# A change to a kernel

A Trainium2 kernel in raw Bass. Each change is traced through the code before it is run; then its result is given, and at the end why.

## The inputs

From the reference program:

~~~python
D_MODEL = 1024
BATCH = 1
SEQ = 256
DEPTH = 1
D_SSD = D_MODEL
SSD_HEAD_DIM = 64
N_SSD_HEADS = D_SSD // SSD_HEAD_DIM
N_GROUPS = 2
HEADS_PER_GROUP = N_SSD_HEADS // N_GROUPS
D_STATE = 128
SSD_CONV = 4
CHUNK = 128
D_XBC = D_SSD + 2 * N_GROUPS * D_STATE
D_SC = D_MODEL
SC_GROUP_DIM = 64
N_SC_GROUPS = D_SC // SC_GROUP_DIM
SC_CONV = 3
D_MIX = D_SSD + D_SC
PROJ_SPLITS = (D_SSD, D_SSD + D_XBC, D_SSD + D_XBC + N_SSD_HEADS,
               D_SSD + D_XBC + N_SSD_HEADS + D_SC, D_SSD + D_XBC + N_SSD_HEADS + 2 * D_SC)
PROJ_DIM = D_SSD + D_XBC + N_SSD_HEADS + 3 * D_SC
N_EXPERTS = 32
TOP_K = 4
EXPERT_FF = D_MODEL
SWIGLU_LIMIT = 7.0
SWIGLU_ALPHA = 1.702
EXPERT_BLOCK = 256
EPS = 1e-5
kernel_name = 'hybrid_ssd_shortconv_moe'
_drawn_inputs = setup_inputs
def setup_inputs(seed: int = 0) -> dict:
    key = jax.random.key(seed)
    ks = jax.random.split(key, 20)
    L, D, E, F = DEPTH, D_MODEL, N_EXPERTS, EXPERT_FF
    nrm = jax.random.normal
    x = nrm(ks[0], (BATCH, SEQ, D), jnp.float32)
    norm1_w = 1.0 + 0.02 * nrm(ks[1], (L, D), jnp.float32)
    col_scale = jnp.ones((PROJ_DIM,), jnp.float32).at[PROJ_SPLITS[1]:PROJ_SPLITS[2]].set(0.1)
    w_in = nrm(ks[2], (L, D, PROJ_DIM), jnp.float32) * (D ** -0.5) * col_scale
    ssd_conv_w = nrm(ks[3], (L, SSD_CONV, D_XBC), jnp.float32) * (SSD_CONV ** -0.5)
    ssd_conv_b = 0.02 * nrm(ks[4], (L, D_XBC), jnp.float32)
    dt0 = jnp.exp(jax.random.uniform(ks[5], (L, N_SSD_HEADS), jnp.float32,
                                     math.log(1e-3), math.log(1e-1)))
    dt_bias = dt0 + jnp.log(-jnp.expm1(-dt0))
    a_log = jnp.log(jax.random.uniform(ks[6], (L, N_SSD_HEADS), jnp.float32, 1.0, 16.0))
    d_skip = 1.0 + 0.1 * nrm(ks[7], (L, N_SSD_HEADS), jnp.float32)
    ssd_norm_w = 1.0 + 0.02 * nrm(ks[8], (L, D_SSD), jnp.float32)
    sc_conv_w = nrm(ks[9], (L, SC_CONV, D_SC), jnp.float32) * (SC_CONV ** -0.5)
    sc_norm_w = 1.0 + 0.02 * nrm(ks[10], (L, D_SC), jnp.float32)
    w_out = nrm(ks[11], (L, D_MIX, D), jnp.float32) * (D_MIX ** -0.5)
    norm2_w = 1.0 + 0.02 * nrm(ks[12], (L, D), jnp.float32)
    w_router = nrm(ks[13], (L, D, E), jnp.float32) * (D ** -0.5)
    b_router = 0.01 * nrm(ks[14], (L, E), jnp.float32)
    w_gate_up = nrm(ks[15], (L, E, D, 2 * F), jnp.float32) * (D ** -0.5)
    b_gate_up = 0.01 * nrm(ks[16], (L, E, 2 * F), jnp.float32)
    w_down = nrm(ks[17], (L, E, F, D), jnp.float32) * (F ** -0.5)
    b_down = 0.01 * nrm(ks[18], (L, E, D), jnp.float32)
    final_norm_w = 1.0 + 0.02 * nrm(ks[19], (D,), jnp.float32)
    return {'x': x, 'norm1_w': norm1_w, 'w_in': w_in, 'ssd_conv_w': ssd_conv_w,
            'ssd_conv_b': ssd_conv_b, 'dt_bias': dt_bias, 'a_log': a_log, 'd_skip': d_skip,
            'ssd_norm_w': ssd_norm_w, 'sc_conv_w': sc_conv_w, 'sc_norm_w': sc_norm_w,
            'w_out': w_out, 'norm2_w': norm2_w, 'w_router': w_router, 'b_router': b_router,
            'w_gate_up': w_gate_up, 'b_gate_up': b_gate_up, 'w_down': w_down, 'b_down': b_down,
            'final_norm_w': final_norm_w}
def setup_inputs(seed=0):
    import zlib
    import numpy as np
    out = dict(_drawn_inputs(seed))
    spreads = {}
    factors = {'b_router': 3.384, 'b_gate_up': 8.0, 'b_down': 8.0, 'final_norm_w': 2.843}
    for name, (base, spread) in spreads.items():
        noise = np.random.default_rng([zlib.crc32(name.encode()), seed]).standard_normal(out[name].shape)
        drawn = base * np.exp(spread * noise) if base else spread * noise
        out[name] = jnp.asarray(drawn.astype(out[name].dtype))
    for name, factor in factors.items():
        out[name] = (out[name] * factor).astype(out[name].dtype)
    return out
~~~

## The kernel

This version passes the check below. Parts that the changes do not touch are left out, as marked.

~~~python
import concourse.bass as bass
from concourse import mybir
from contextlib import ExitStack
F32 = mybir.dt.float32
F32R = mybir.dt.float32r
I32 = mybir.dt.int32
U32 = mybir.dt.uint32
ALU = mybir.AluOpType
ACT = mybir.ActivationFunctionType
AX = mybir.AxisListType
ds = bass.ds
P = 128
D = 1024
T = 256
TT = T // P
KD = D // P
HEADS = 16
HDIM = D // HEADS
GROUPS = 2
NSTATE = 128
XBC = D + 2 * GROUPS * NSTATE
XT = XBC // P
SSD_TAPS = 4
SC_TAPS = 3
E = 32
TOPK = 4
FF = 1024
EPS = 1e-5
LIMIT = 7.0
SW_ALPHA = 1.702
C_Z, C_XBC = 0, D
C_DT = C_XBC + XBC
C_GB = C_DT + HEADS
C_GC = C_GB + D
C_U = C_GC + D
BLK = 256
A_BLOCKS = XBC // BLK
B_TURNS = D // BLK
WSLOTS = 4
SLOTS = 64
ROUNDS = T // SLOTS
PAIRS = E // 2
RING = 8
CHUNKS = 12
EPAD = E + 2
R_DS = 0
R_N1 = R_DS + KD
R_CW = R_N1 + KD
R_CB = R_CW + SSD_TAPS * XT
R_SCW = R_CB + XT
R_SN = R_SCW + SC_TAPS * KD
R_SCN = R_SN + KD
R_N2 = R_SCN + KD
ROWS = R_N2 + KD
def spread(ap, axis, n):
    shape = list(ap.shape)
    index = [slice(None)] * len(shape)
    index.insert(axis, None)
    shape.insert(axis, n)
    return ap[tuple(index)].broadcast_to(shape)
class Chain:
    def __init__(self, eng, sem):
        self.eng, self.sem, self.n, self.base = eng, sem, 0, 0
    def turn(self, turn, steps):
        self.base, self.n = turn * steps, 0
    def add(self, ins):
        self.n += 1
        ins.then_inc(self.sem, 1)
    def step(self, ins):
        self.add(ins)
        self.eng.wait_ge(self.sem, self.base + self.n)
def hybrid_layer(nc, x, norm1_w, w_in, ssd_conv_w, ssd_conv_b, dt_bias, a_log, d_skip, ssd_norm_w,
                 sc_conv_w, sc_norm_w, w_out, norm2_w, w_router, b_router, w_gate_up, b_gate_up,
                 w_down, b_down, final_norm_w, out):
    acum_dram = nc.dram_tensor("acum_scratch", (TT, HEADS, P), F32).ap()
    with ExitStack() as ctx:
        def sb(name, shape, dt=F32):
            return ctx.enter_context(nc.sbuf_tensor(name, shape, dt))
        def sem(name):
            return ctx.enter_context(nc.semaphore(name))
# ... lines 81 to 83 left out
        def over(name, shape, at_float):
            return nc.alloc_sbuf_tensor_at(name, shape, F32R, offset=base + 4 * at_float)
# ... lines 86 to 92 left out
        bdn_parts = over("bdn_parts", [P, D], RING * 4096 + 16384)
        bias_hi = sb("bias_hi", [P, 512], F32R)
        sele = sb("sele", [P, P], F32R)
        ident = sb("ident", [P, P])
        upto = sb("upto", [P, P])
        after = sb("after", [P, P])
        before = sb("before", [P, P])
# ... lines 100 to 104 left out
        def part(n):
            a = small[:, used[0]:used[0] + n]
            used[0] += n
            return a
# ... lines 109 to 138 left out
        at = [0]
        def scratch(n):
            a = flat[:, at[0]:at[0] + n]
            at[0] += n
            return a
# ... lines 144 to 162 left out
        FREE_AFTER_SCAN = 4
        assert at[0] <= FREE_AFTER_SCAN * 4096
        at[0] = FREE_AFTER_SCAN * 4096
# ... lines 166 to 168 left out
        FREE_AFTER_SUMS = 5
# ... lines 170 to 196 left out
        ps = ctx.enter_context(nc.psum_tensor("ps", [P, 8, 512], F32))
# ... lines 198 to 206 left out
        bgu_loaded = sem("bgu_loaded")
        bias_hi_ready = sem("bias_hi_ready")
        bias_parts_ready = sem("bias_parts_ready")
        final_row_loaded = sem("final_row_loaded")
        chunk0_full = sem("chunk0_full")
# ... lines 212 to 236 left out
        hi_ready = sem("hi_ready")
        lo_dve = sem("lo_dve")
        lo_pool = sem("lo_pool")
        sc_lo_ready = sem("sc_lo_ready")
        g_lo_ready = sem("g_lo_ready")
# ... lines 242 to 271 left out
        ms_ready = sem("ms_ready")
        mix_rstd_ready = sem("mix_rstd_ready")
        mix_ps = sem("mix_ps")
        mix_taken = sem("mix_taken")
# ... lines 276 to 315 left out
        CONSTS = 7
        GATHER_PARTS = (slice(0, 2), slice(2, 4), slice(4, KD))
        ADD_BANKS = (2, 3, 6, 7)
        ROW_LOADS = 8
        LAST = A_BLOCKS + 4 * B_TURNS
        OUT_BLOCKS = 8
        OUT_ROWS = [D + 256 * i for i in range(4)] + [256 * i for i in range(4)]
        BLOCKS = LAST + OUT_BLOCKS
        def wait_block(eng, b):
            if b == LAST + 3:
                eng.wait_ge(mix_ps, 4)
            elif b == LAST + 4:
                eng.wait_ge(blk_done, LAST + 4)
            elif b == LAST + 5:
                eng.wait_ge(mix_ps, 8)
            else:
                eng.wait_ge(blk_done, b + 1)
        BIAS_PIECES = [(raw, parts_, slice(c, c + 512)) for raw, parts_, n in
                       ((bdn, bdn_parts, D), (bgu, bgu_parts, 2 * FF)) for c in range(0, n, 512)]
        block = ctx.enter_context(nc.Block())
        def flag_set(eng):
            return eng.value_load(overflow[0:1, 0:1], min_val=0, max_val=1) > 0
        @block.sync
        def _(sp):
            def w_in_block(slot, col):
                return sp.dma_start(wblk[:, slot, :].rearrange("p (k n) -> p k n", k=KD),
                                    w_in[:, ds(col, BLK)].rearrange("(k p) n -> p k n", p=P))
# ... lines 343 to 352 left out
            sp.dma_start(skip2[0:KD, :], d_skip.rearrange("(q a) -> q a", a=2)).then_inc(rows_loaded, 16)
            for b in range(A_BLOCKS):
                if b >= WSLOTS:
                    sp.wait_ge(lo_dve, b - WSLOTS + 1)
                    sp.wait_ge(lo_pool, b - WSLOTS + 1)
                w_in_block(b % WSLOTS, C_XBC + BLK * b).then_inc(wblk_full[b % WSLOTS], 16)
            with sp.Fori(0, B_TURNS) as q:
                for j, col in enumerate((C_Z, C_GC, C_U, C_GB)):
                    b = A_BLOCKS + j
                    sp.wait_ge(lo_dve, q * 4 + (b - WSLOTS + 1))
                    sp.wait_ge(lo_pool, q * 4 + (b - WSLOTS + 1))
                    w_in_block(b % WSLOTS, q * BLK + col).then_inc(wblk_full[b % WSLOTS], 16)
            def w_out_block(i):
                b = LAST + i
                sp.wait_ge(lo_dve, b - WSLOTS + 1)
                sp.wait_ge(lo_pool, b - WSLOTS + 1)
                sp.dma_start(wblk[:, b % WSLOTS, :].rearrange("p (k n) -> p k n", k=2),
                             w_out[OUT_ROWS[i]:OUT_ROWS[i] + 2 * P, :].rearrange("(k p) n -> p k n", p=P))\
                    .then_inc(wblk_full[b % WSLOTS], 16)
            def load_chunk(pair, c, first=False):
                e = (pair + c // CHUNKS) * 2 + c % 2
                step = c % CHUNKS // 2
                slot = (c - 1) % RING
                dst, full = ring[:, slot, :], ring_full[slot]
                if first and c == 0:
                    dst, full = chunk0, chunk0_full
                if step < 4:
                    src = w_gate_up[ds(e, 1), step * 256:step * 256 + 256, :]
                    sp.dma_start(dst.rearrange("p (k n) -> p k n", k=2),
                                 src.rearrange("o (k p) n -> p (o k) n", p=P)).then_inc(full, 16)
                else:
                    step -= 4
                    src = w_down[ds(e, 1), step * 512:step * 512 + 512, :]
                    sp.dma_start(dst.rearrange("p (k n) -> p k n", k=4),
                                 src.rearrange("o (k p) n -> p (o k) n", p=P)).then_inc(full, 16)
            def load_pass(rnd, first):
                done = rnd * (PAIRS * CHUNKS)
                if not first:
                    for c in range(RING + 1):
                        sp.wait_ge(chunk_done, done + (c - RING + 1))
                        load_chunk(0, c)
                with sp.Fori(0, PAIRS // 2 - 1) as t:
                    for c in range(RING + 1, RING + 1 + 2 * CHUNKS):
                        sp.wait_ge(chunk_done, done + t * (2 * CHUNKS) + (c - RING + 1))
                        load_chunk(t * 2, c)
                t = PAIRS // 2 - 1
                for c in range(RING + 1, 2 * CHUNKS - 2):
                    sp.wait_ge(chunk_done, done + (t * 2 * CHUNKS + c - RING + 1))
                    load_chunk(t * 2, c)
                for half in range(2):
                    for c in range(2 * CHUNKS - 2, 2 * CHUNKS):
                        slot = (c - 1) % RING
                        sp.wait_ge(chunk_done, done + (t * 2 * CHUNKS + c - RING + 1))
                        src = w_down[PAIRS * 2 - 2 + c % 2, 512 + half * 256:512 + half * 256 + 256, :]
                        sp.dma_start(ring[:, slot, half * 2048:half * 2048 + 2048].rearrange("p (k n) -> p k n", k=2),
                                     src.rearrange("(k p) n -> p k n", p=P))\
                            .then_inc(ring_full[slot] if half else last_half, 16)
            for i in range(6):
                w_out_block(i)
            sp.wait_ge(y_ps, 4)
            sp.wait_ge(sc_scaled, 2 * B_TURNS)
            sp.wait_ge(sc_summed, B_TURNS)
            sp.wait_ge(g_ready, 4)
            load_chunk(0, 1)
            load_chunk(0, 2)
            sp.wait_ge(g_lo_ready, 4)
            sp.wait_ge(g_scaled, 2 * KD)
            for n in range(2):
                sp.dma_start(bgu[n * E:n * E + E, :], b_gate_up).then_inc(bgu_loaded, 16)
            w_out_block(6)
            load_chunk(0, 3)
            w_out_block(7)
            load_chunk(0, 4)
            sp.wait_ge(ms_ps, 1)
            load_chunk(0, FREE_AFTER_SUMS)
            sp.wait_ge(mix_ps, 4)
            load_chunk(0, 0, first=True)
            sp.wait_ge(mix_ps, 12)
            for c in range(FREE_AFTER_SUMS + 1, RING + 1):
                load_chunk(0, c)
            load_pass(0, True)
            sp.wait_ge(route_ready, 1)
            with sp.If(flag_set(sp)):
                with sp.Fori(1, ROUNDS) as rnd:
                    load_pass(rnd, False)
            for t in range(TT):
                sp.wait_ge(out_ready, t + 1)
                sp.dma_start(out[t * P:(t + 1) * P, :], weighted[t]).then_inc(out_stored, 16)
            sp.wait_ge(out_stored, 16 * TT)
        @block.gpsimd
        def _(pool):
            chain = Chain(pool, pool_step)
            for tile, value in ((ident, 0.0), (upto, 1.0), (after, 1.0), (before, 1.0), (ones, 1.0)):
                chain.step(pool.memset(tile[:, :], value))
            pool.memset(power, -0.5).then_inc(consts_made, 1)
            for tile, how, fill, sign in ((ident, ALU.not_equal, 1.0, 1), (upto, ALU.is_ge, 0.0, 1),
                                          (after, ALU.is_gt, 0.0, -1), (before, ALU.is_gt, 0.0, 1)):
                pool.affine_select(out=tile[:, :], in_=tile[:, :], compare_op=how, fill=fill, base=0,
                                   pattern=[[sign, P]], channel_multiplier=-sign).then_inc(consts_made, 1)
            pool.iota(iota[:, :], pattern=[[1, T]], base=0, channel_multiplier=0,
                      allow_small_or_imprecise_dtypes=True).then_inc(consts_made, 1)
            pool.memset(cnt[:, 0:1], 0.0).then_inc(consts_made, 1)
            def root(dst, sums, n, scale):
                chain.step(pool.tensor_scalar(dst, sums, scale, EPS, ALU.mult, ALU.add))
                return pool.tensor_tensor(dst, dst, power[:, 0:n], ALU.pow)
            pool.wait_ge(consts_made, CONSTS)
            for t in range(TT):
                pool.wait_ge(sumsq_ready, t + 1)
                root(rstd[:, t:t + 1], sumsq[:, t:t + 1], 1, 1.0 / D).then_inc(rstd_ready, 1)
            def split_lo(slot, ready):
                pool.wait_ge(hi_ready, ready)
                pool.tensor_tensor(wlo[:, slot % 2, 1024:2048], wblk[:, slot, 1024:2048],
                                   whi[:, slot % 2, 1024:2048].bitcast(F32), ALU.subtract).then_inc(lo_pool, 1)
            for b in range(4):
                split_lo(b % WSLOTS, 2 * b + 2)
            pool.wait_ge(acumT_ready, 1)
            pool.dma_start(acum_dram.rearrange("c e i -> e c i"),
                           acumT[0:HEADS, :].rearrange("e (c i) -> e c i", c=TT)).then_inc(acum_stored, 16)
            for b in range(4, 6):
                split_lo(b % WSLOTS, 2 * b + 2)
            pool.wait_ge(acum_stored, 16)
            pool.dma_start(mt.rearrange("p c e i -> p (c e i)"),
                           acum_dram.rearrange("c e i -> (c e i)").partition_broadcast(P))\
                .then_inc(acum_spread[0], 16)
            pool.dma_start(cs.rearrange("p e i -> p (e i)"),
                           acum_dram[1].rearrange("e i -> (e i)").partition_broadcast(P))\
                .then_inc(acum_spread[1], 16)
            for b in range(6, 12):
                split_lo(b % WSLOTS, 2 * b + 2)
            def sc_squares(q):
                pool.wait_ge(sc_ready, q + 1)
                dst = sq_sc if isinstance(q, int) and q == 0 else sq_turn
                pool.tensor_tensor(dst, conv, conv, ALU.mult).then_inc(sc_squared, 1)
                if dst is sq_turn:
                    pool.wait_ge(sc_squared, q + 1)
                    pool.tensor_tensor(sq_sc, sq_sc, sq_turn, ALU.add).then_inc(sc_summed, 1)
                    pool.wait_ge(sc_summed, q)
            sc_squares(0)
            for b in range(12, 16):
                split_lo(b % WSLOTS, 2 * b + 2)
            sc_squares(1)
            pool.wait_ge(xdt_ready, 2)
            pool.wait_ge(decay_ready, 1)
            pool.tensor_tensor(xdd.rearrange("p (e n) -> p e n", e=HEADS),
                               xdt[:, 0, :].rearrange("p (e n) -> p e n", e=HEADS),
                               spread(decay_out, 2, HDIM), ALU.mult).then_inc(xdd_ready, 1)
            with pool.Fori(2, B_TURNS) as q:
                for b in range(8, 12):
                    split_lo(b % WSLOTS, q * 8 + (2 * b + 2))
                sc_squares(q)
            pool.tensor_tensor(sq_sc[:, 0:T], sq_sc[:, 0:T], sq_sc[:, T:2 * T], ALU.add).then_inc(sc_summed, 1)
            pool.wait_ge(moe_params, 64)
            pool.wait_ge(chan_ready, 1)
            pool.tensor_tensor(wr, wr, spread(chan[:, R_N2:R_N2 + KD], 2, E), ALU.mult).then_inc(wr_ready, 1)
            for g in range(GROUPS):
                pool.wait_ge(g_scaled, 8 * (g + 1))
                chain.step(pool.tensor_tensor(sq_ssd[:, 4 * g:4 * g + 2, :], sq_ssd[:, 4 * g:4 * g + 2, :],
                                              sq_ssd[:, 4 * g + 2:4 * g + 4, :], ALU.add))
                pool.tensor_tensor(sq_ssd[:, 4 * g, :], sq_ssd[:, 4 * g, :], sq_ssd[:, 4 * g + 1, :], ALU.add)\
                    .then_inc(g_summed, 1)
            for b in range(LAST + 2, LAST + 5):
                split_lo(b % WSLOTS, 2 * b + 2)
            pool.wait_ge(ms_ready, 2)
            pool.tensor_tensor(mix_rstd, mix_ms, power, ALU.pow).then_inc(mix_rstd_ready, 1)
            for b in range(LAST + 5, BLOCKS):
                split_lo(b % WSLOTS, 2 * b + 2)
            for n, t in enumerate((1, 0)):
                pool.wait_ge(sumsq2_ready, 2 * n + 2)
                chain.step(pool.tensor_tensor(rstd[:, t:t + 1], sumsq2[:, 2 * t:2 * t + 1],
                                              sumsq2[:, 2 * t + 1:2 * t + 2], ALU.add))
                root(rstd[:, t:t + 1], rstd[:, t:t + 1], 1, 1.0 / D).then_inc(rstd2_ready, 1)
            pool.wait_ge(logit_ps, 2)
            pool.dma_start(final_row, final_norm_w.partition_broadcast(P)).then_inc(final_row_loaded, 16)
            for t in range(TT):
                pool.wait_ge(last_sq, t + 1)
                root(rstd[:, t:t + 1], sumsq[:, t:t + 1], 1, 1.0 / D).then_inc(last_rstd, 1)
        @block.scalar
        def _(act):
            chain = Chain(act, act_step)
            for t in range(TT):
                act.wait_ge(x_loaded[t], 16)
                act.activation(xn[:, t, :], h[:, t, :], ACT.Square, accum_out=sumsq[:, t:t + 1])\
                    .then_inc(sumsq_ready, 1)
            act.dma_start(wdt, w_in[:, C_DT:C_DT + HEADS].rearrange("(k p) n -> p k n", p=P))\
                .then_inc(wdt_loaded, 16)
            def split_hi(b):
                act.wait_ge(wblk_full[b % WSLOTS], 16 * (b // WSLOTS + 1))
                if b >= 2:
                    wait_block(act, b - 2)
                for n in range(2):
                    cols = slice(n * 1024, n * 1024 + 1024)
                    act.activation(whi[:, b % 2, cols], wblk[:, b % WSLOTS, cols], ACT.Copy)\
                        .then_inc(hi_ready, 1)
            act.wait_ge(rstd_ready, 2)
            act.activation(xn[:, 1, :], h[:, 1, :], ACT.Copy, scale=rstd[:, 1:2]).then_inc(xn_ready, 1)
            act.dma_start(dtb_row, dt_bias.partition_broadcast(P)).then_inc(dt_rows_loaded, 16)
            act.dma_start(a_row, a_log.partition_broadcast(P)).then_inc(dt_rows_loaded, 16)
            split_hi(0)
            act.wait_ge(chan_ready, 1)
            for k in range(KD - 2, KD):
                act.wait_ge(xT_ps, k // 2 + 1)
                act.activation(xnT[:, k, :], ps[:, 4 + k // 2, (k % 2) * T:(k % 2) * T + T], ACT.Copy,
                               scale=chan[:, R_N1 + k:R_N1 + k + 1]).then_inc(xT_act, 1)
            for n in range(2):
                act.wait_ge(xT_dve, 2 + n)
                if n == 1:
                    act.wait_ge(xT_act, 2)
                act.activation(xg_hi[:, 4 * n:4 * n + 4, :], xnT[:, 4 * n:4 * n + 4, :], ACT.Copy)\
                    .then_inc(xhi_ready, 1)
            split_hi(1)
            act.dma_start(wr, w_router.rearrange("(k p) n -> p k n", p=P)).then_inc(moe_params, 16)
            act.dma_start(br_row, b_router.partition_broadcast(P)).then_inc(moe_params, 16)
            for n in range(2):
                act.dma_start(bdn[n * E:n * E + E, :], b_down).then_inc(moe_params, 16)
            act.wait_ge(dt_rows_loaded, 32)
            chain.step(act.activation(a_row, a_row, ACT.Exp))
            act.wait_ge(dtx_ready, 1)
            act.activation(dt_s, dt_x, ACT.Exp, scale=-1.0).then_inc(dt_exp, 1)
            def conv_tap_block(b):
                for s in range(2):
                    n = 2 * b + s
                    dst = xs[:, n, :] if n < KD else bcT[:, n - KD, :]
                    act.activation(dst, ps[:, b % 4, s * T:s * T + T], ACT.Identity,
                                   scale=chan[:, R_CW + 3 * XT + n:R_CW + 3 * XT + n + 1],
                                   bias=chan[:, R_CB + n:R_CB + n + 1]).then_inc(conv_tap, 1)
            def conv_sigmoid(b):
                act.wait_ge(conv_sum, b + 1)
                src = xs[:, 2 * b:2 * b + 2, :] if b < 4 else bcT[:, 2 * b - KD:2 * b - KD + 2, :]
                if b > 0:
                    act.wait_ge(xbc_ready, b)
                act.activation(sig.rearrange("p (n t) -> p n t", n=2), src, ACT.Sigmoid).then_inc(conv_sig, 1)
# ... lines 584 to 629 left out
            for q in range(KD):
# ... lines 631 to 633 left out
                act.activation(sq_ssd[:, q, :], xs[:, q, :], ACT.Square).then_inc(g_scaled, 1)
            for n, b in enumerate(range(LAST + 2, BLOCKS)):
                split_hi(b)
                raw, parts_, cols = BIAS_PIECES[n]
                if n == 0:
                    act.wait_ge(moe_params, 64)
                elif n == 2:
                    act.wait_ge(bgu_loaded, 32)
                if n > 0:
                    act.wait_ge(bias_parts_ready, n)
                act.activation(parts_[0:E, cols], raw[0:E, cols], ACT.Copy).then_inc(bias_hi_ready, 1)
                act.activation(bias_hi[E:2 * E, :], raw[E:2 * E, cols], ACT.Copy).then_inc(bias_hi_ready, 1)
            for n, t in enumerate((1, 0)):
                for m in range(2):
                    act.wait_ge(mix_taken, 8 + 2 * n + m + 1)
                    cols = slice((1 - m) * 512, (1 - m) * 512 + 512)
                    act.activation(x2[:, t, cols], h[:, t, cols], ACT.Square,
                                   accum_out=sumsq2[:, 2 * t + m:2 * t + m + 1]).then_inc(sumsq2_ready, 1)
                if n == 1:
# ... lines 653 to 656 left out
                act.activation(x2[:, t, :], h[:, t, :], ACT.Copy, scale=rstd[:, t:t + 1]).then_inc(x2_ready, 1)
            for n, t in enumerate((1, 0)):
                act.wait_ge(max_ready, n + 1)
                act.activation(gates3[:, t, 0:E], logit[:, t, :], ACT.Exp, bias=negmax[:, t:t + 1])\
# ... lines 661 to 681 left out
            def expert_pass(rnd):
                with act.Fori(0, PAIRS) as p:
                    item(rnd * PAIRS + p, rnd * (PAIRS + 1) + p)
# ... lines 685 to 694 left out
        def _(dve):
            chain = Chain(dve, dve_step)
            def sent(ins, sem_, value):
                ins.then_inc(sem_, 1)
                dve.wait_ge(sem_, value)
# ... lines 700 to 711 left out
            def build_sele(g, p):
                for n in range(2):
                    ins = dve.tensor_copy(sele[n * E:n * E + E, :].rearrange("p (a j) -> p a j", a=2),
                                          spread(ident[n * E:n * E + E, ds(p * 2 + n * E, 2)], 2, SLOTS))
                ins.then_inc(sele_ready, 1)
            def split_lo(b):
                dve.wait_ge(hi_ready, 2 * b + 1)
                dve.tensor_tensor(wlo[:, b % 2, 0:1024], wblk[:, b % WSLOTS, 0:1024],
                                  whi[:, b % 2, 0:1024].bitcast(F32), ALU.subtract).then_inc(lo_dve, 1)
            split_lo(0)
            dve.wait_ge(xT_dve, 3)
            dve.wait_ge(xT_act, 2)
            for n in range(2):
                half = slice(4 * n, 4 * n + 4)
                dve.wait_ge(xhi_ready, n + 1)
                dve.tensor_tensor(xg_lo[:, half, :], xnT[:, half, :], xg_hi[:, half, :].bitcast(F32),
                                  ALU.subtract).then_inc(xlo_ready, 1)
            dve.wait_ge(dt_ps, 1)
            dve.tensor_copy(dtT[0:HEADS, :], ps[0:HEADS, 4, 0:T]).then_inc(dtT_ready, 1)
# ... lines 731 to 773 left out
            def conv_silu(b):
                dst = xs[:, 2 * b:2 * b + 2, :] if b < 4 else bcT[:, 2 * b - KD:2 * b - KD + 2, :]
                dve.wait_ge(conv_sig, b + 1)
                sent(dve.tensor_tensor(dst, dst, sig.rearrange("p (n t) -> p n t", n=2), ALU.mult),
                     xbc_ready, b + 1)
# ... lines 779 to 788 left out
            def take_xdt(m):
                c, n = divmod(m, 2)
                dve.wait_ge(xs_tok_ps, m + 1)
                heads = slice(c * HEADS + 8 * n, c * HEADS + 8 * n + 8)
                sent(dve.tensor_tensor(xdt[:, c, n * 512:n * 512 + 512].rearrange("p (e d) -> p e d", e=8),
                                       ps[:, 4 + m, :].rearrange("p (e d) -> p e d", e=8),
                                       spread(dtv[:, heads], 2, HDIM), ALU.mult), xdt_ready, m + 1)
            def difference(c):
                dve.wait_ge(acum_spread[0], 16)
                chain.step(dve.tensor_tensor(mt[:, c], mt[:, c],
                                             spread(acum_j[:, c * HEADS:c * HEADS + HEADS], 2, P), ALU.subtract))
            def cap(c):
                sent(dve.tensor_scalar(mt[:, c], mt[:, c], 0.0, None, ALU.min), seg_ready, c + 1)
            def mask_scores():
                dve.wait_ge(cb_ps, 1)
                sent(dve.tensor_tensor(cbt.rearrange("p c g i -> p (c g) i"),
                                       ps[:, 4, :].rearrange("p (n i) -> p n i", i=P),
                                       spread(upto[:, :], 1, TT * GROUPS), ALU.mult), cb_taken, 1)
            def decayed_scores(m):
                c, g = divmod(m, GROUPS)
                dve.wait_ge(seg_exp, c + 1)
                sent(dve.tensor_tensor(mt[:, c, 8 * g:8 * g + 8, :], mt[:, c, 8 * g:8 * g + 8, :],
                                       spread(cbt[:, c, g, :], 1, 8), ALU.mult), mt_ready, m + 1)
            def decayed_c(g):
                dve.wait_ge(cs_exp, 1)
                sent(dve.tensor_tensor(cs[:, 8 * g:8 * g + 8, :], cs[:, 8 * g:8 * g + 8, :],
                                       spread(bcT[:, 2 + g, P:2 * P], 1, 8), ALU.mult), mt_ready, 5 + g)
            beside = {(0, 0): [lambda: difference(0)],
                      (0, 1): [lambda: cap(0), lambda: difference(1)],
                      (1, 0): [lambda: take_xdt(0), lambda: take_xdt(1), lambda: cap(1)],
                      (1, 1): [lambda: take_xdt(2), lambda: take_xdt(3)],
                      (2, 0): [mask_scores, lambda: decayed_scores(0)],
                      (2, 1): [lambda: decayed_scores(1), lambda: decayed_scores(2)],
                      (3, 0): [lambda: decayed_scores(3), lambda: decayed_c(0)],
                      (3, 1): [lambda: decayed_c(1)]}
            for q in range(B_TURNS):
                b = A_BLOCKS + 4 * q
                for step in range(4):
                    split_lo(b + step + 2)
                    if step == 0:
                        dve.wait_ge(z_sig, q + 1)
                        sent(dve.tensor_tensor(zs[:, 2 * q:2 * q + 2, :],
                                               ps[:, b % 4, :].rearrange("p (n t) -> p n t", n=2),
                                               sig.rearrange("p (n t) -> p n t", n=2), ALU.mult),
                             zs_ready, q + 1)
                    elif step == 2:
                        dve.wait_ge(gc_ready, q + 1)
                        dve.wait_ge(blk_done, b + 3)
                        sent(dve.tensor_tensor(prod, ps[:, (b + 2) % 4, :], gcs, ALU.mult), prod_ready, q + 1)
                        if q > 0:
                            dve.wait_ge(sc_squared, q)
                        for s in range(2):
                            tap = R_SCW + 2 * KD + 2 * q + s
                            ins = dve.tensor_scalar(conv[:, s * T:s * T + T], prod[:, s * T:s * T + T],
                                                    chan[:, tap:tap + 1], None, ALU.mult)
                            (chain.step if s else chain.add)(ins)
                        for back in range(1, SC_TAPS):
                            for s in range(2):
                                tap = R_SCW + (SC_TAPS - 1 - back) * KD + 2 * q + s
                                dst = conv[:, s * T + back:s * T + T]
                                ins = dve.scalar_tensor_tensor(
                                    out=dst, in0=prod[:, s * T:s * T + T - back], scalar=chan[:, tap:tap + 1],
                                    in1=dst, op0=ALU.mult, op1=ALU.add)
                                (chain.step if s else chain.add)(ins)
                    elif step == 3:
                        dve.wait_ge(blk_done, b + 4)
                        sent(dve.tensor_tensor(conv, ps[:, (b + 3) % 4, :], conv, ALU.mult), sc_ready, q + 1)
                        dve.wait_ge(sc_scaled, 2 * q + 2)
                        for s in range(2):
                            n = 2 * q + s
                            dve.scalar_tensor_tensor(
                                out=gsc_lo[:, n, :], in0=conv[:, s * T:s * T + T],
                                scalar=chan[:, R_SCN + n:R_SCN + n + 1], in1=gsc_hi[:, n, :].bitcast(F32),
                                op0=ALU.mult, op1=ALU.subtract).then_inc(sc_lo_ready, 1)
                    for piece in beside.get((q, step), ()):
                        piece()
            for b in range(4):
                dve.wait_ge(y_ps, b + 1)
                for s in range(2):
                    n = 2 * b + s
                    chain.step(dve.scalar_tensor_tensor(
                        out=xs[:, n, :], in0=xs[:, n, :], scalar=chan[:, R_DS + n:R_DS + n + 1],
                        in1=ps[:, 4 + b, s * T:s * T + T], op0=ALU.mult, op1=ALU.add))
                sent(dve.tensor_tensor(xs[:, 2 * b:2 * b + 2, :], xs[:, 2 * b:2 * b + 2, :],
                                       zs[:, 2 * b:2 * b + 2, :], ALU.mult), g_ready, b + 1)
            for n in range(KD):
                dve.wait_ge(g_scaled, 2 * n + 1)
                ins = dve.scalar_tensor_tensor(out=xg_lo[:, n, :], in0=xs[:, n, :],
                                               scalar=chan[:, R_SN + n:R_SN + n + 1],
                                               in1=xg_hi[:, n, :].bitcast(F32), op0=ALU.mult, op1=ALU.subtract)
                if n % 2:
                    ins.then_inc(g_lo_ready, 1)
            def bias_lo(n):
                raw, parts_, cols = BIAS_PIECES[n]
                dve.wait_ge(bias_hi_ready, 2 * n + 2)
                dve.tensor_tensor(parts_[E:2 * E, cols], raw[E:2 * E, cols], bias_hi[E:2 * E, :].bitcast(F32),
                                  ALU.subtract).then_inc(bias_parts_ready, 1)
            split_lo(LAST + 2)
            bias_lo(0)
            split_lo(LAST + 3)
            bias_lo(1)
            def add_group(g, bank0, quarters=range(4)):
                for n in quarters:
                    t, half = divmod(3 - n, 2)
                    dve.wait_ge(mix_ps, 4 * g + n + 1)
                    cols = slice(half * 512, half * 512 + 512)
                    sent(dve.scalar_tensor_tensor(out=h[:, t, cols], in0=ps[:, bank0 + 3 - n, :],
                                                  scalar=mix_rstd[:, 2 * g + t:2 * g + t + 1],
                                                  in1=h[:, t, cols], op0=ALU.mult, op1=ALU.add),
                         mix_taken, 4 * g + n + 1)
            split_lo(LAST + 4)
            bias_lo(2)
            dve.wait_ge(ms_ps, 1)
            dve.tensor_scalar(mix_ms[:, 0:TT], ps[:, 4, 0:TT], 1.0 / D, EPS, ALU.mult, ALU.add)\
                .then_inc(ms_ready, 1)
            dve.tensor_scalar(mix_ms[:, TT:3 * TT], ps[:, 4, TT:3 * TT], 1.0 / 512, EPS, ALU.mult, ALU.add)\
                .then_inc(ms_ready, 1)
            dve.wait_ge(mix_rstd_ready, 1)
            add_group(0, 0)
            split_lo(LAST + 5)
            bias_lo(3)
            split_lo(LAST + 6)
            bias_lo(4)
            add_group(1, 4)
            split_lo(LAST + 7)
            bias_lo(5)
            build_sele(0, 0)
            dve.wait_ge(moe_params, 64)
            def copy_hT(n, m):
                dve.wait_ge(hT_ps, 2 * n + m + 1)
                dve.tensor_copy(hT[:, 1 - n, 4 * (1 - m):4 * (1 - m) + 4, :],
                                ps[:, 4 + 2 * n + m, :].rearrange("p (k j) -> p k j", k=4))\
                    .then_inc(hT_dve, 1)
            add_group(2, 0, range(3))
            copy_hT(0, 0)
            copy_hT(0, 1)
            copy_hT(1, 0)
            for n, t in enumerate((1, 0)):
                if n == 1:
                    add_group(2, 0, (3,))
                dve.wait_ge(rstd2_ready, n + 1)
                dve.wait_ge(logit_ps, n + 1)
                chain.step(dve.scalar_tensor_tensor(out=logit[:, t, :], in0=ps[:, 4 + 2 * n, 0:E],
                                                    scalar=rstd[:, t:t + 1], in1=br_row,
                                                    op0=ALU.mult, op1=ALU.add))
                chain.step(dve.max(top8[:, 8 * t:8 * t + 8], logit[:, t, :]))
                chain.step(dve.max_index(topi[:, t, :], top8[:, 8 * t:8 * t + 8], logit[:, t, :]))
                chain.step(dve.tensor_copy(topi_f[:, 8 * t:8 * t + 8], topi[:, t, :]))
                chain.step(dve.tensor_tensor(hot, spread(iota[:, 0:E], 1, TOPK),
                                             spread(topi_f[:, 8 * t:8 * t + TOPK], 2, E), ALU.is_equal))
                sent(dve.tensor_reduce(mask[:, t, :], hot.rearrange("p n e -> p e n"), AX.X, ALU.add),
                     mask_ready, n + 1)
                sent(dve.tensor_scalar(negmax[:, t:t + 1], top8[:, 8 * t:8 * t + 1], -1.0, None, ALU.mult),
                     max_ready, n + 1)
                if n == 0:
                    chain.step(dve.memset(gates3[:, :, E:EPAD], 0.0))
                    chain.step(dve.memset(posm3[:, :, E:EPAD], -1.0))
            dve.wait_ge(pos_ps, 1)
            chain.step(dve.scalar_tensor_tensor(out=posm3[:, :, 0:E],
                                                in0=ps[:, 6, 0:TT * E].rearrange("p (t e) -> p t e", t=TT),
                                                scalar=1.0, in1=mask, op0=ALU.add, op1=ALU.mult))
            sent(dve.tensor_scalar(posm3[:, :, 0:E], posm3[:, :, 0:E], -1.0, None, ALU.add), slots_ready, 1)
            def finish_routing():
                dve.wait_ge(exp_ready, 2)
                chain.step(dve.tensor_tensor(gates3[:, :, 0:E], gates3[:, :, 0:E], mask, ALU.mult))
                chain.step(dve.tensor_reduce(gsum, gates3[:, :, 0:E], AX.X, ALU.add))
                chain.step(dve.reciprocal(gsum, gsum))
                chain.step(dve.tensor_tensor(gates3[:, :, 0:E], gates3[:, :, 0:E], spread(gsum, 2, E), ALU.mult))
                dve.wait_ge(pos_ps, 2)
                chain.step(dve.tensor_copy(hot[:, 0, :], ps[:, 7, 0:E]))
                chain.step(dve.tensor_tensor(hot[:, 0, :], hot[:, 0, :], ps[:, 7, E:2 * E], ALU.add))
                chain.step(dve.tensor_reduce(cnt[:, 1:2], hot[:, 0, :], AX.X, ALU.max))
                sent(dve.tensor_scalar(overflow[:, :], cnt[:, 1:2], float(SLOTS), None, ALU.is_gt),
                     route_ready, 1)
            moe = Chain(dve, dve_moe)
            ITEM_STEPS = 6
            quad = "p t (a j) -> p t a j"
            def build_sel(g, p, rnd):
                slots = iota[:, ds(rnd * SLOTS, SLOTS)]
                sent(dve.tensor_tensor(sel.rearrange(quad, a=2), spread(spread(slots, 1, 2), 1, TT),
                                       spread(posm3[:, :, ds(p * 2, 2)], 3, SLOTS), ALU.is_equal),
                     sel_ready, g + 1)
            def take_gathered(tiles, n, ks):
                dve.wait_ge(gather_ps, tiles + (n + 1))
                dve.tensor_tensor(xsel[:, ks, :],
                                  ps[:, 4:6, :].rearrange("p b (k j) -> p (b k) j", j=P)[:, ks, :],
                                  spread(chan[:, R_N2 + ks.start:R_N2 + ks.stop], 2, P), ALU.mult)\
                    .then_inc(xsel_ready, 1)
            def item(i, g, p, rnd):
                moe.turn(i, ITEM_STEPS)
                for n, ks in enumerate(GATHER_PARTS):
                    take_gathered(i * 2 + g, n, ks)
                build_sel(g + 1, p + 1, rnd)
# ... lines 982 to 1005 left out
                for n in range(4):
                    half, t = divmod(n, 2)
                    cols = slice(half * 512, half * 512 + 512)
                    dve.wait_ge(add_ps, i * 4 + (n + 1))
                    ins = dve.tensor_tensor(h[:, t, cols], h[:, t, cols], ps[:, ADD_BANKS[n], :], ALU.add)
                    if n == 1:
                        sent(ins, add_taken, i + 1)
# ... lines 1013 to 1043 left out
        def _(pe):
# ... lines 1045 to 1062 left out
            def w_in_block(b, bank):
                slot, ready = b % 2, b + 1
                pe.wait_ge(hi_ready, ready * 2)
                for s in range(2):
# ... lines 1067 to 1071 left out
                    if s == 0:
                        pe.wait_ge(lo_dve, ready)
                        pe.wait_ge(lo_pool, ready)
                    for k in range(KD):
                        w = wlo[:, slot, k * BLK + s * P:k * BLK + s * P + P]
# ... lines 1077 to 1098 left out
            def b_turn(q):
                for j in range(4):
                    b = A_BLOCKS + 4 * q + j
                    if q == 0:
                        pe.wait_ge(conv_sum, b - 3)
                    else:
                        pe.wait_ge((zs_ready, gc_ready, prod_ready, sc_ready)[j], q)
                    w_in_block(b, b % 4)
# ... lines 1107 to 1138 left out
            def heads(q):
                for s in range(2):
                    e = 2 * q + s
                    yield e, slice(e * HDIM, e * HDIM + HDIM), slice(s * HDIM, s * HDIM + HDIM)
            pe.wait_ge(state_ready, 1)
            for q in range(KD):
                bank, at_col = 4 + q // 2, (q % 2) * T
                for e, cols, rows_ in heads(q):
                    pe.matmul(ps[rows_, bank, at_col:at_col + P], xdt[:, 0, cols], mt[:, 0, e, :],
                              start=True, stop=True)
                for e, cols, rows_ in heads(q):
                    pe.matmul(ps[rows_, bank, at_col + P:at_col + T], xdt[:, 1, cols], mt[:, 1, e, :],
                              start=True, stop=False)
                for e, cols, rows_ in heads(q):
                    mm = pe.matmul(ps[rows_, bank, at_col + P:at_col + T], state[:, cols], cs[:, e, :],
                                   start=False, stop=True)
                if q % 2:
                    mm.then_inc(y_ps, 1)
            def bias(g, banks, last_bank=3):
                pe.wait_ge(sele_ready, g + 1)
                for n in banks:
                    mm = pe.matmul(ps[:, n, :], sele[0:2 * E, :], bgu_parts[0:2 * E, n * 512:n * 512 + 512], start=True,
                                   stop=False, skip_group_check=True)
                if banks[-1] == last_bank:
                    mm.then_inc(bias_made, 1)
            def hT_half(n, m):
                t, half = 1 - n, 1 - m
                pe.wait_ge(mix_taken, 8 + 2 * n + m + 1)
                for k in range(4):
                    c = (4 * half + k) * P
                    mm = pe.transpose(ps[:, 4 + 2 * n + m, k * P:k * P + P], h[:, t, c:c + P], ident[:, :])
                mm.then_inc(hT_ps, 1)
            def logits(n, halves_):
                t = 1 - n
                for m in halves_:
                    if n == 1 and m == 1:
                        pe.wait_ge(hT_act, 1)
                    else:
                        pe.wait_ge(hT_dve, 2 * n + m + 1)
                    for kk in range(4):
                        k = 4 * (1 - m) + kk
                        mm = pe.matmul(ps[:, 4 + 2 * n, 0:E], hT[:, t, k, :], wr[:, k, :],
                                       start=(m == 0 and kk == 0), stop=(m == 1 and kk == 3))
                return mm
            def out_products(b, src_hi, src_lo, tile, t, half, bank, first, last):
                dst = ps[:, bank, :]
                cols = [kk * 1024 + half * 512 for kk in range(2)]
                tok = slice(t * P, t * P + P)
                for kk in range(2):
                    w = whi[:, b % 2, cols[kk]:cols[kk] + 512]
                    pe.matmul(dst, src_hi[:, tile + kk, tok], w, start=(first and kk == 0), stop=False)
                    pe.matmul(dst, src_lo[:, tile + kk, tok], w, start=False, stop=False)
                for kk in range(2):
                    w = wlo[:, b % 2, cols[kk]:cols[kk] + 512]
                    mm = pe.matmul(dst, src_hi[:, tile + kk, tok], w, start=False, stop=(last and kk == 1))
                return mm
            def wait_parts(b):
                pe.wait_ge(hi_ready, 2 * b + 2)
                pe.wait_ge(lo_dve, b + 1)
                pe.wait_ge(lo_pool, b + 1)
            def square_sums():
                pe.wait_ge(sc_summed, B_TURNS)
                pe.wait_ge(g_summed, GROUPS)
                pe.wait_ge(g_ready, 4)
                for n, src in enumerate((sq_sc, sq_ssd[:, 0, :], sq_ssd[:, 4, :])):
                    for t in range(TT):
                        mm = pe.matmul(ps[:, 4, TT * n + t:TT * n + t + 1], src[:, t * P:t * P + P],
                                       ones[:, 0:1], start=True, stop=True)
                mm.then_inc(ms_ps, 1)
            def out_group(blocks, src_hi, src_lo, tile0, bank0):
                for n, i in enumerate(blocks):
                    final = n == len(blocks) - 1
                    wait_parts(LAST + i)
                    for r in range(4):
                        t, half = divmod(3 - r, 2)
                        mm = out_products(LAST + i, src_hi, src_lo, tile0 + 2 * n, t, half, bank0 + 3 - r,
                                          n == 0, final)
                        if final:
# ... lines 1217 to 1228 left out
            pe.wait_ge(wr_ready, 1)
            last = [LAST + 6, LAST + 7]
            for n, r in ((0, 0), (0, 1), (0, 2), (1, 0), (1, 1), (1, 2), (0, 3), (1, 3)):
                t, half = divmod(3 - r, 2)
# ... lines 1233 to 1237 left out
                if (n, r) == (0, 3):
# ... lines 1239 to 1242 left out
                    logits(1, (0,))
            pe.wait_ge(bias_parts_ready, len(BIAS_PIECES))
            bias(0, (2,))
            hT_half(1, 1)
# ... lines 1247 to 1253 left out
            def gather(g, n, tiles=None):
                if n == 0:
                    pe.wait_ge(sel_ready, g + 1)
                elif n == 1:
                    pe.wait_ge(xsel_ready, tiles + 1)
                for k in range(KD)[GATHER_PARTS[n]]:
                    for t in range(TT):
                        mm = pe.matmul(ps[:, 4 + k // 4, (k % 4) * P:(k % 4) * P + P],
                                       x2[:, t, k * P:k * P + P], sel[:, t, :], start=(t == 0), stop=(t == TT - 1))
                mm.then_inc(gather_ps, 1)
            def halves(bank, lhs, w, first, last):
                for a in range(2):
                    mm = pe.matmul(ps[a * 64:a * 64 + 64, bank, :], lhs[:, a * 64:a * 64 + 64], w[a],
                                   start=first, stop=last, skip_group_check=True)
                    yield mm
            def item(i, g, t, u, last_of=None):
                def chunk_pair(step):
                    c = u * CHUNKS + 2 * step
                    slots_ = []
                    for a in range(2):
                        if c + a == 0 and isinstance(t, int) and t == 0:
                            pe.wait_ge(chunk0_full, 16)
                            slots_.append(chunk0)
                            continue
                        slot = (c + a - 1) % RING
                        pe.wait_ge(ring_full[slot], t * 48 + 16 * ((c + a - 1) // RING + 1))
                        slots_.append(ring[:, slot, :])
                    return slots_
# ... lines 1282 to 1367 left out
_INS = ['x', 'norm1_w', 'w_in', 'ssd_conv_w', 'ssd_conv_b', 'dt_bias', 'a_log', 'd_skip', 'ssd_norm_w',
        'sc_conv_w', 'sc_norm_w', 'w_out', 'norm2_w', 'w_router', 'b_router', 'w_gate_up', 'b_gate_up',
        'w_down', 'b_down', 'final_norm_w']
def kernel(**inputs):
# ... lines 1372 to 1377 left out
    for name in _INS:
# ... lines 1379 to 1382 left out
        args.append(nc.dram_tensor(f"in_{name}", a.shape, _mybir.dt.from_np(a.dtype), kind="ExternalInput").ap())
    out = nc.dram_tensor("out", (256, 1024), _mybir.dt.float32, kind="ExternalOutput").ap()
# ... lines 1385 to 1388 left out
~~~

## The check

Each version is built for the chip and then run in the instruction-level simulator with its race detector on. The run must end, and the outputs must be finite and agree with the reference within bounds. A version can fail by a data race, a semaphore race, a deadlock, NaN or inf, wrong values, a read of memory that it has not written, or a refusal by the build. The simulator fills memory that was never written with NaN and refuses most reads of bytes that still belong to an earlier tile.

## Change 1, to the kernel above

~~~diff
--- before.py
+++ after.py
@@ -414,11 +414,11 @@
             sp.wait_ge(sc_summed, B_TURNS)
             sp.wait_ge(g_ready, 4)
             load_chunk(0, 1)
-            load_chunk(0, 2)
             sp.wait_ge(g_lo_ready, 4)
             sp.wait_ge(g_scaled, 2 * KD)
             for n in range(2):
                 sp.dma_start(bgu[n * E:n * E + E, :], b_gate_up).then_inc(bgu_loaded, 16)
+            load_chunk(0, 2)
             w_out_block(6)
             load_chunk(0, 3)
             w_out_block(7)
@@ -510,12 +510,25 @@
                                               sq_ssd[:, 4 * g + 2:4 * g + 4, :], ALU.add))
                 pool.tensor_tensor(sq_ssd[:, 4 * g, :], sq_ssd[:, 4 * g, :], sq_ssd[:, 4 * g + 1, :], ALU.add)\
                     .then_inc(g_summed, 1)
-            for b in range(LAST + 2, LAST + 5):
+            def bias_lo(n):
+                raw, parts_, cols = BIAS_PIECES[n]
+                pool.wait_ge(bias_hi_ready, 2 * n + 2)
+                pool.wait_ge(lo_pool, LAST + 3 + n)
+                if n == 2:
+                    pool.wait_ge(mix_rstd_ready, 1)
+                pool.tensor_tensor(parts_[E:2 * E, cols], raw[E:2 * E, cols], bias_hi[E:2 * E, :].bitcast(F32),
+                                   ALU.subtract).then_inc(bias_parts_ready, 1)
+                pool.wait_ge(bias_parts_ready, n + 1)
+            for n, b in enumerate(range(LAST + 2, LAST + 5)):
                 split_lo(b % WSLOTS, 2 * b + 2)
+                if n < 2:
+                    bias_lo(n)
             pool.wait_ge(ms_ready, 2)
             pool.tensor_tensor(mix_rstd, mix_ms, power, ALU.pow).then_inc(mix_rstd_ready, 1)
+            bias_lo(2)
             for b in range(LAST + 5, BLOCKS):
                 split_lo(b % WSLOTS, 2 * b + 2)
+                bias_lo(b - LAST - 2)
             for n, t in enumerate((1, 0)):
                 pool.wait_ge(sumsq2_ready, 2 * n + 2)
                 chain.step(pool.tensor_tensor(rstd[:, t:t + 1], sumsq2[:, 2 * t:2 * t + 1],
@@ -878,15 +891,8 @@
                                                in1=xg_hi[:, n, :].bitcast(F32), op0=ALU.mult, op1=ALU.subtract)
                 if n % 2:
                     ins.then_inc(g_lo_ready, 1)
-            def bias_lo(n):
-                raw, parts_, cols = BIAS_PIECES[n]
-                dve.wait_ge(bias_hi_ready, 2 * n + 2)
-                dve.tensor_tensor(parts_[E:2 * E, cols], raw[E:2 * E, cols], bias_hi[E:2 * E, :].bitcast(F32),
-                                  ALU.subtract).then_inc(bias_parts_ready, 1)
             split_lo(LAST + 2)
-            bias_lo(0)
             split_lo(LAST + 3)
-            bias_lo(1)
             def add_group(g, bank0, quarters=range(4)):
                 for n in quarters:
                     t, half = divmod(3 - n, 2)
@@ -897,7 +903,6 @@
                                                   in1=h[:, t, cols], op0=ALU.mult, op1=ALU.add),
                          mix_taken, 4 * g + n + 1)
             split_lo(LAST + 4)
-            bias_lo(2)
             dve.wait_ge(ms_ps, 1)
             dve.tensor_scalar(mix_ms[:, 0:TT], ps[:, 4, 0:TT], 1.0 / D, EPS, ALU.mult, ALU.add)\
                 .then_inc(ms_ready, 1)
@@ -906,12 +911,9 @@
             dve.wait_ge(mix_rstd_ready, 1)
             add_group(0, 0)
             split_lo(LAST + 5)
-            bias_lo(3)
             split_lo(LAST + 6)
-            bias_lo(4)
             add_group(1, 4)
             split_lo(LAST + 7)
-            bias_lo(5)
             build_sele(0, 0)
             dve.wait_ge(moe_params, 64)
             def copy_hT(n, m):
~~~

### Trace

1. The diff, in order.
   - Sync: `load_chunk(0, 2)` (ring slot 1, `ring_full[1]`) moves from before the `g_lo_ready` wait to after both `bgu` DMAs.
   - Pool: a new `bias_lo(n)` writes `parts_[E:2 * E, cols]`, reads `raw` and `bias_hi`, waits on `bias_hi_ready`, `lo_pool` and, for n = 2, `mix_rstd_ready`, and increments `bias_parts_ready`. It is called for n = 0..5.
   - DVE: the definition and calls 0..5 disappear, along with six waits on `bias_hi_ready`.

2. The chunk move. `slot = (c - 1) % RING` gives slot 1 for c = 2, with `full = ring_full[1]`. The next load of slot 1 is c = 10, issued in `load_pass`, which stays later. The new position is behind more waits (`g_lo_ready` 4, `g_scaled` 16), so the slot can only be freer. Does `bgu` need chunk 2? No, it has its own semaphore at 32. The first load of slot 1 still contributes 16 before any second load. Closed.

3. Block counts on Pool. `LAST` = 6 + 16 = 22. Before the new code Pool splits 4 + 2 + 6 + 4 = 16 blocks, then two Fori trips of four, so `lo_pool` totals 24 = LAST + 2. After block LAST + 2 it is LAST + 3, matching `LAST + 3 + n` for n = 0. After LAST + 3 it is LAST + 4 (n = 1). After LAST + 4 it is LAST + 5, which `bias_lo(2)` asks for. In the last loop b = LAST + 5 gives n = 3 and waits LAST + 6, and b = LAST + 7 gives n = 5 and waits LAST + 8. Every awaited increment was issued earlier on Pool, so none of these waits can stick.

4. Number of pieces. `BIAS_PIECES` has 1024/512 = 2 plus 2048/512 = 4, so six. Pool calls n = 0, 1 in the first loop, 2 after `mix_rstd`, then 3, 4, 5. `bias_parts_ready` reaches 6, which PE awaits through `len(BIAS_PIECES)`. DVE has no remaining call, so only one engine increments that semaphore, and no semaphore race arises from two producers.

5. Does the ACT/Pool handshake form a cycle? ACT at n: `split_hi(LAST + 2 + n)`, then for n > 0 `wait_ge(bias_parts_ready, n)`, then two increments of `bias_hi_ready`.
   - n = 0: ACT needs `moe_params` 64 and Pool needs `bias_hi_ready` 2. ACT needs nothing from `bias_lo(0)` first.
   - n = 1: ACT needs parts 1, already made. Pool then reaches 4.
   - n = 2: `split_hi(LAST + 4)` needs `blk_done` LAST + 3, i.e. PE past block LAST + 2, whose `lo_pool` LAST + 3 precedes `bias_lo(0)`. ACT also needs `bgu_loaded` 32. Sync reaches those DMAs before `w_out_block(6)`, after waits on the DVE and ACT g work, which precede all this.
   - Pool's `ms_ready` wait needs DVE's `split_lo(LAST + 4)` and `ms_ps`. `square_sums` needs `g_summed`, incremented before the first bias call. PE's exact position for it is left out, but even after group 0 it needs only `lo_pool` LAST + 4.
   - n = 3: `split_hi(LAST + 5)` needs `mix_ps` 4, which needs block LAST + 3 only.
   - n = 4: it needs `blk_done` LAST + 4 and block LAST + 6. `w_out_block(6)` waits `lo_pool` LAST + 3.
   - n = 5: it needs `mix_ps` 8, so `lo_pool` LAST + 6, made before `bias_lo(3)`. `w_out_block(7)` waits `lo_pool` LAST + 4, also early.
   No cycle closes among the printed waits.

6. PE side. Group 2 needs banks 0 to 3 back from `add_group(0, 0)`, which needs `mix_rstd_ready`, still incremented before `bias_lo(2)`. The wait for six parts comes after all group 2 products. `bias_lo(5)` depends on ACT at `mix_ps` 8, not on anything PE does after that wait.

7. Data of each piece. `bias_hi[E:2 * E]` is written by ACT before count 2n + 2, and its rewrite waits for parts n + 1, now raised by Pool's completed read. `bdn` is covered by Pool's own earlier `wait_ge(moe_params, 64)`. `bgu` reaches Pool through ACT: `bgu_loaded` 32 precedes `bias_hi_ready` 6. All bytes are read after they are written.

8. Is the destination free for Pool? `bdn_parts` sits in an overlaid region, so DVE program order might have protected it. ACT writes partitions 0..31 of the same columns before raising `bias_hi_ready`, and Pool waits for that count. Any 128-partition tensor underneath had to be finished for ACT already, and Pool inherits that order. For `bgu_parts` the chain also includes `g_lo_ready` 4 through sync. This suspicion ends well for the writes.

9. Operand rules. All three operands are in SBUF, and the Trainium skill's PSUM page bars Pool only from PSUM. Partitions start at 32 for outputs and inputs alike, shape [32, 512]. Pool's `split_lo` already subtracts a bitcast `whi` into `wlo` the same way. The skill's GPSIMD page warns that a Pool instruction reading partitions another core wrote needs a semaphore wait. Here every core stays on its own partitions, and the code waits on `bias_parts_ready, n + 1` anyway.

10. What did DVE's removed work order implicitly? Formerly `mix_taken` 9 followed `bias_lo(5)` on DVE, so ACT's write of `x2` and DVE's `copy_hT` came after the last read of `bgu`. Now `mix_taken` 9 follows only `lo_pool` LAST + 8, which precedes `bias_lo(5)`. If `x2` or `hT` shared bytes with `bgu` or the parts, this would race. The placements of `bgu`, `x2` and `hT` are in left-out lines, so no overlap is shown. `bgu` is loaded once `xs` has been read by both the ACT squares and the DVE g products, which suggests it sits over `xs`, but says nothing of `x2`.

11. Later users. `xsel` writes follow `gather_ps`, hence PE's wait for six parts. `sele` is built independently. Pool's `final_row` DMA is behind `bias_lo(5)` in Pool's own order and behind its closing wait. Chunk loads after `mix_ps` 12 were not ordered behind piece 5 before either, since `mix_ps` 12 precedes PE's parts wait. They therefore gain no new hazard of that kind from the printed lines.

12. DVE's other accesses. `split_lo` still waits `hi_ready`, and `whi`/`wlo` reuse rests on ACT's `wait_block`. `add_group` touches `h` and PSUM behind `mix_ps`. None needed `bias_hi_ready`.

13. Weighing. Counts, handshake and operands close. The riskiest new access is Pool's read of `bgu` in `bias_lo(5)`: its data is closed by ACT's `act.wait_ge(bgu_loaded, 32)`. Its release before `x2` and `hT` writes rests on unseen placement, and a data race there is the main remaining way to fail. The forecast is a pass, with that reserve.

Verdict before the run: it passes the check (chance of passing: 71 in 100).

### Result

The version passed the check.

## Why change 1 passed

A near version failed with a data race:

~~~text
RaceCondition: Serialization hazard (Pool instruction with Q7 core 2 reading SBUF partitions 32-47 then Pool instruction with Q7 core 0 reading SBUF partitions 32-47): the earlier instruction is Pool instruction #63 and engine Pool is only synchronized with Pool instructions through #61 when the current instruction issues; two Q7 cores both reading, or both writing, the same 16 SBUF partitions at the same time can corrupt data and hang the Pool engine (seen on trn2 hardware). Make the Pool engine wait for the earlier instruction's completion before it issues the current one.
Earlier instruction:
[cut]
~~~

From that version to this one:

~~~diff
--- before.py
+++ after.py
@@ -514,6 +514,10 @@
                 raw, parts_, cols = BIAS_PIECES[n]
                 pool.wait_ge(bias_hi_ready, 2 * n + 2)
+                pool.wait_ge(lo_pool, LAST + 3 + n)
+                if n == 2:
+                    pool.wait_ge(mix_rstd_ready, 1)
                 pool.tensor_tensor(parts_[E:2 * E, cols], raw[E:2 * E, cols], bias_hi[E:2 * E, :].bitcast(F32),
                                    ALU.subtract).then_inc(bias_parts_ready, 1)
+                pool.wait_ge(bias_parts_ready, n + 1)
             for n, b in enumerate(range(LAST + 2, LAST + 5)):
                 split_lo(b % WSLOTS, 2 * b + 2)
~~~

The weak place is Pool switching between instructions that start at partition 0 and `bias_lo`, whose operands start at `E` = 32. Cores are counted from the operand's start partition (settled fact), so core 2 serves partitions 32-47 in the full-width `split_lo`, and core 0 serves them in `bias_lo`. The message gives the rule: two Q7 cores must not read, or write, the same 16 partitions at once, and Pool must wait for the earlier instruction's completion.

The near version lacks three waits. Its message names core 2, then core 0, reading 32-47, with #63 unfinished and Pool synchronized only through #61. The pair is likely a `split_lo` followed by `bias_lo`. `pool.wait_ge(lo_pool, LAST + 3 + n)` prevents that: after block LAST + 2 + n, `lo_pool` reaches exactly LAST + 3 + n. For n = 2 the preceding instruction is the full-width `pow`, covered by `pool.wait_ge(mix_rstd_ready, 1)`. The reverse switch, `bias_lo` to the next full-width instruction, is covered by `pool.wait_ge(bias_parts_ready, n + 1)`. Dropping any one of the three alone is not run.

Before the change `bias_lo` ran on DVE, so these Pool switches did not exist. The skill's GPSIMD page also says consecutive Pool instructions are not a barrier between cores.

On a chip. No chip run of this version is shown, and a pass in the simulator leaves that open.

The trace in hindsight. The outcome was right, but the deciding hazard was not reached. Step 3 counted the `lo_pool` values correctly, only as a question of sticking.

Step 9 is false: "every core stays on its own partitions". Core 2 serves 32-47 in `split_lo` and core 0 serves them in `bias_lo`; the wait on `bias_parts_ready, n + 1` that it mentions as "anyway" guards the switch back to full-width instructions, and the `lo_pool` wait guards the order that the message reports.

Step 11 is false: "were not ordered behind piece 5 before either". `logits(1, (0,))` waits `hT_dve` 3, raised by `copy_hT(1, 0)`, which stood after `bias_lo(5)` on DVE, and it precedes the product (1, 3) that completes group 2.

Steps 6, 10 and 11 lean on left-out lines. The pass shows no detected overlap race for the placements doubted in step 10.

To carry over. When work moves to Pool with operands that start at a partition other than 0, work out which Q7 core serves each 16 partitions in its neighbours too. Check for a completion wait on both sides of each switch, whatever tensors are touched.
